# Two-layer transformer forward pass with several attention kinds and gated branches

A Trainium2 kernel in raw Bass, and a series of changes to it. Each change is traced through the code, then its result is given.

The kernel runs 256 rows of width 1024 through a chain of projections, attention heads, feed-forward layers and gated branches, with one instruction stream per engine and hand-written semaphores. SP streams the weight chunks into stages; ACT makes a high part of each chunk (`hi_done`), DVE the remainder (`lo_done`), and PE forms each product from three matmuls that accumulate in PSUM. Activations are transposed on PE into PSUM banks, copied out by ACT (`turn_hi`) and completed with their remainder by DVE (`turn_lo`). At the end DVE adds the last residual and multiplies by the gain in `row_g`, ACT sums the squares of each half, DVE adds the two sums, ACT takes the root, and DVE takes its reciprocal. DVE then scales columns 0:512 of `a2_out(t)` and ACT columns 512:1024, and SP stores each half after waiting on `rms_done` or `final_scaled`.

## The inputs

The reference program's inputs, by name, type and shape:

~~~text
x: float32 [1, 256, 1024]
ab_w_in: float32 [1, 1024, 1440]
ab_q_norm: float32 [1, 384]
ab_w_uq: float32 [1, 384, 768]
ab_kv_norm: float32 [1, 256]
ab_w_ukv: float32 [1, 256, 1024]
ab_sinks: float32 [1, 8]
ab_w_out: float32 [1, 1024, 1024]
cd_w_in: float32 [1, 1024, 3080]
cd_b_forget: float32 [1, 8]
cd_rel_bias: float32 [1, 320, 8]
cd_w_out: float32 [1, 1024, 1024]
ln1_g: float32 [2, 1024]
ln1_b: float32 [2, 1024]
ffn_w_gate: float32 [2, 1024, 2816]
ffn_w_up: float32 [2, 1024, 2816]
ffn_w_down: float32 [2, 2816, 1024]
ln2_g: float32 [2, 1024]
ln2_b: float32 [2, 1024]
mem_2: float32 [1, 256, 1024]
norm_g_2: float32 [1, 1024]
mem_norm_g_2: float32 [1, 1024]
final_norm_g_2: float32 [1024]
w_in_2: float32 [1, 1024, 9472]
w_mem_kv_2: float32 [1, 1024, 1024]
gmlp_ln_g_2: float32 [1, 768]
w_spatial_2: float32 [1, 6, 128, 128]
b_spatial_2: float32 [1, 6, 128]
w_branch_a_2: float32 [1, 768, 1024]
w_branch_b_2: float32 [1, 768, 1024]
w_branch_c_2: float32 [1, 512, 1024]
w_out_2: float32 [1, 1024, 1024]
~~~

## The kernel

This version passes the check below. Parts that the changes do not touch are left out, as marked.

~~~python
from collections import namedtuple
from contextlib import ExitStack
import numpy as np
import concourse.bass as bass
from concourse import mybir
F32 = mybir.dt.float32
F32R = mybir.dt.float32r
ACT = mybir.ActivationFunctionType
ALU = mybir.AluOpType
P = 128
TT = 2
S = TT * P
D = 1024
CH = 64
MASKED = -1e30
HALF_D = D // 2
MLA_H, MLA_NOPE, MLA_ROPE, MLA_V = 8, 64, 32, 64
MLA_D = MLA_NOPE + MLA_ROPE
Q_RANK, KV_RANK = 384, 256
SWA_H, SWA_KV, HD = 8, 2, 64
FOX_H = CK_H = 8
AB_W = Q_RANK + KV_RANK + MLA_ROPE + SWA_H * HD + 2 * SWA_KV * HD
CD_W = 3 * FOX_H * HD + FOX_H + 3 * CK_H * HD
FF = 2816
ALPHA = 4 ** 0.25
LN_EPS, RMS_EPS = 1e-5, 1e-6
REL, REL_PITCH = 320, 384
MOBA_H, XA_H, HD2 = 6, 4, 128
AW, BW, CW = MOBA_H * HD2, 6 * 128, XA_H * HD2
ROT2 = 16
NS = 4
SLOT = 1024
WS = 2 * NS
TAIL = 4
# ... lines 35 to 49 left out
GEMMS, CHUNKS = plan_gemms()
WIDE = [g.name for g in GEMMS.values() if g.n == D]
WIDTH = [g.kp * g.n for g in GEMMS.values() for _ in range(g.steps * g.kc // g.kp)]
# ... lines 53 to 60 left out
TURNS = plan_turns()
# ... lines 62 to 67 left out
AFTER_NORM = ("up0", "cd_in", "up1", "in_a")
# ... lines 69 to 87 left out
W_SLOT, FREED_BY = plan_slots()
# ... lines 89 to 100 left out
STAGE, STAGE_USE, STAGE_LAST = plan_stages()
LEAD = NS
# ... lines 103 to 107 left out
STREAMS = {"l0": (0, 16), "l1": (16, 32), "moba": (32, 38), "xa": (38, 42)}
L1_SLOTS = {11: 0, 12: 1, 13: 2, 14: 3, 15: 4, 16: 5, 17: 6, 18: 7, 20: 8, 21: 9, 22: 10, 25: 11, 26: 12, 27: 13}
def paired(h):
    return h < 8 or 16 <= h < 32
# ... lines 112 to 118 left out
MEM_K, MEM_V, TAB = 0, 1024, 2048
# ... lines 120 to 122 left out
EXTRA = 5120
ARENA = 14144
def view(base, offset, dims):
    return bass.AP(tensor=base.tensor, offset=base.offset + offset, ap=[base.ap[0]] + [list(d) for d in dims])
def build_program(nc, d, out):
    with ExitStack() as ctx:
        def sb(name, shape, dt=F32):
            return ctx.enter_context(nc.sbuf_tensor(name, shape, dt))
        def sem(name):
            return ctx.enter_context(nc.semaphore(name))
# ... lines 133 to 144 left out
        fox_rows = nc.dram_tensor("fox_rows", [FOX_H, S], F32, kind="Internal").ap()
# ... lines 146 to 169 left out
        psum = ctx.enter_context(nc.psum_tensor("psum", [P, 8, 512], F32))
        TURN_BANKS = {"cq": (2, 3), "ckv": (2, 3), "o0a": (0, 1), "o1a": (0, 1)}
        QK_BANK, LOGIT_BANK, PT_BANK, O_BANK = 4, 5, 6, 7
        def turn_bank(name, g):
            return psum[:, TURN_BANKS.get(name, (4, 5))[g % 2], :]
        def turn_parts(name, tiles):
            kc, g0 = TURNS[name]
            per = -(-kc // 4)
            return [(g0 + t * per + q, t, 4 * q, min(4, kc - 4 * q)) for t in tiles for q in range(per)]
# ... lines 179 to 195 left out
                                                           sem("cum_ready"), sem("cum_copied"))
        rel_ready, wsp_ready = sem("rel_ready"), sem("wsp_ready")
        fox_stored, fox_spread, fox_masked = sem("fox_stored"), sem("fox_spread"), sem("fox_masked")
        key_twice = sem("key_twice")
        vn_ready, mixed, gated_b = sem("vn_ready"), sem("mixed"), sem("gated_b")
        y_ready, stored, final_sum = sem("y_ready"), sem("stored"), sem("final_sum")
        gained, final_scaled = sem("gained"), sem("final_scaled")
        loads = ["x0", "x1", "ident", "mem_g", "mem", "gains", "rope", "swa", "masks", "heads", "ln0", "ln1", "ln2",
                 "ln3",
                 "rel", "cum", "norm_g", "gmlp_g", "final_g", "wsp", "bsp"]
        loaded = {n: sem(f"loaded_{n}") for n in loads}
        def cols(at, width):
            return arena[:, at:at + width]
        def region(at, width):
# ... lines 210 to 227 left out
        SWA_AT = Q_RANK + KV_RANK + MLA_ROPE
        SWA_GROUP = (2 + SWA_H // SWA_KV) * HD
        FOX_AT = FOX_H
        CK_AT = FOX_AT + 3 * FOX_H * HD
# ... lines 232 to 272 left out
        def w_hi(c, at, n):
            s = W_SLOT[c]
            return base_hi[:, s, at:at + n] if s < NS else extra_hi[:, s - NS, at:at + n]
        def w_lo(c, at, n):
            s = W_SLOT[c]
            return base_lo[:, s, at:at + n] if s < NS else extra_lo[:, s - NS, at:at + n]
# ... lines 279 to 281 left out
        def read(name, steps):
            u = GEMMS[name].u0 + steps - 1
            return acc_free[u % 2], TT * (u // 2 + 1)
        block = ctx.enter_context(nc.Block())
        @block.sync
        def _(sp):
            def load_x(t):
                sp.dma_start(x[:, t, :], d["x"][t * P:(t + 1) * P, :]).then_inc(loaded[f"x{t}"], 16)
            load_x(0)
            sp.dma_start(ident[:, :], d["ident"]).then_inc(loaded["ident"], 16)
            def load_chunk(g, n):
                c = g.c0 + n
                if STAGE_LAST[c] >= 0:
                    sp.wait_ge(lo_done, STAGE_LAST[c] + 1)
                sp.dma_start(stage_of(c, WIDTH[c]), d["w_" + g.name][n]).then_inc(staged[STAGE[c]], 16)
            for g in GEMMS.values():
                if g.name[:2] == "up":
                    users = GEMMS["ukv" if g.name == "up0" else "down0"]
                    sp.wait_ge(chunk_used, users.c0 + users.steps * users.kc // users.kp)
                if g.name == "up1":
                    sp.wait_ge(max_ready, 24)
                for n in range(g.steps * g.kc // g.kp):
                    load_chunk(g, n)
                    if g.c0 + n == 1:
                        load_x(1)
            for t in range(TT):
                for j in range(2):
                    cut = slice(j * 512, (j + 1) * 512)
                    sp.wait_ge(*((final_scaled, t + 1) if j else (rms_done, 10 + 2 * t)))
                    sp.dma_start(out[t * P:(t + 1) * P, cut], a2_out(t)[:, cut]).then_inc(stored, 16)
            sp.wait_ge(stored, 16 * 2 * TT)
        @block.gpsimd
        def _(pool):
            def load(name, dst, src):
                pool.dma_start(dst, src).then_inc(loaded[name], 16)
            def row(src, n):
                return bass.AP(tensor=src.tensor, offset=src.offset, ap=[[0, P], [1, n]])
            pool.memset(no_mask[:, :], 0.0).then_inc(constants_set, 1)
            pool.wait_ge(hi_done, 2)
            load("mem_g", row_g[:, :], row(d["mem_norm_g"], D))
            load("mem", mem_x, d["mem"].rearrange("(t p) n -> p t n", t=TT))
            load("gains", gains, row(d["gains"], Q_RANK + KV_RANK))
            load("heads", head_par[:, :, :].rearrange("p a h -> p (a h)"), row(d["head_par"], 16))
            pool.wait_ge(hi_done, 2 * NS)
            load("swa", table, d["swa"])
            load("rope", rope[:, :, :, :], d["rope"])
            pool.wait_ge(hi_done, 3 * NS)
            load("masks", masks[:, :, :], d["masks"])
            load("ln0", ln_par[:, :, :].rearrange("p a n -> p (a n)"),
# ... lines 331 to 333 left out
            load("wsp", wsp[:, :, :], d["wsp"])
            pool.wait_ge(loaded["wsp"], 16)
            pool.affine_select(out=wsp[:, :, :], in_=wsp[:, :, :], compare_op=ALU.is_ge, fill=0.0, base=0,
                               pattern=[[0, 6], [1, P]], channel_multiplier=-1).then_inc(wsp_ready, 1)
            pool.wait_ge(head_done, STREAMS["l0"][1])
            rel = d["rel"]
            for h in range(0, CK_H, 2):
                if h:
                    pool.wait_ge(pool_step, h)
                for at, keys in ((0, P), (P, S)):
                    load("rel", probs_t[:, :, at:at + keys],
                         bass.AP(tensor=rel.tensor, offset=h * REL_PITCH, ap=[[1, P], [REL_PITCH, 2], [1, keys]]))
                pool.wait_ge(loaded["rel"], 16 * (h + 2))
                for at, keys in ((0, P), (P, S)):
                    pool.tensor_scalar(table[:, h:h + 2, at:at + keys],
                                       view(probs_t[:, 0, 0:1], at + keys - 1, [[512, 2], [-1, keys]]),
                                       HD ** 0.5, None, ALU.mult).then_inc(pool_step, 1)
            pool.wait_ge(pool_step, CK_H)
            pool.memset(table[0:CH, :, CH:P], MASKED).then_inc(rel_ready, 1)
# ... lines 353 to 368 left out
            for k in range(1, 4):
                pool.wait_ge(x_ready, 2 * TT * k)
                if k == 1:
                    load("cum", cum_tri, d["cum"])
# ... lines 373 to 381 left out
        def _(pe):
            def turn(name, src, ready, tiles=range(TT)):
                for part in turn_parts(name, tiles):
                    turn_part(part, name, src, ready)
            def turn_tile(name, src, t, ready, count):
                for q, part in enumerate(turn_parts(name, [t])):
                    turn_part(part, name, tile_of(src), [(ready, count + q)])
            def turn_part(part, name, src, ready):
                g, t, k0, w = part
                for s, v in ready:
                    pe.wait_ge(s, v)
                if g >= 2:
                    pe.wait_ge(turn_lo, g - 1)
                for k in range(w):
                    last = pe.transpose(turn_bank(name, g)[:, k * P:(k + 1) * P], src(k0 + k, t), ident[:, :])
                last.then_inc(turned, 1)
            def step(g, j, hi, lo, k0=0, turned_by=None, between=None, second=None):
                u, cps = g.u0 + j, g.kc // g.kp
                pair = u % 2
                passes = [(t,) for t in range(TT)] if second else [tuple(range(TT))]
                for tiles in passes:
                    if second:
                        second(tiles[0])
                    if u >= 2:
                        pe.wait_ge(acc_free[pair], 2 * (u // 2) - (tiles == (0,)))
                    for m in range(cps):
                        n = j * cps + m
                        c = g.c0 + n
                        for kk in range(g.kp):
                            k = m * g.kp + kk
                            wh, wl = w_hi(c, kk * g.n, g.n), w_lo(c, kk * g.n, g.n)
                            for t in tiles:
                                turn_of = turned_by is not None and j == 0 and turned_at(turned_by, t, k)
                                acc = psum[:, 2 * pair + t, 0:g.n]
                                ah, al = hi[:, k0 + k, t * P:(t + 1) * P], lo[:, k0 + k, t * P:(t + 1) * P]
                                pe.wait_ge(hi_done, c + 1)
                                if turn_of:
                                    pe.wait_ge(turn_hi, turn_of)
                                pe.matmul(acc, ah, wh, start=(k == 0), stop=False)
                                pe.wait_ge(lo_done, c + 1)
                                pe.matmul(acc, ah, wl, start=False, stop=False)
                                if turn_of:
                                    pe.wait_ge(turn_lo, turn_of)
                                last = pe.matmul(acc, al, wh, start=False, stop=(k == g.kc - 1))
                        if tiles[-1] == 1:
                            last.then_inc(chunk_used, 1)
                            if between and n in between:
                                between[n]()
            def gemm(name, hi, lo, k0=0, turned_by=None, between=None, second=None, first=0):
                g = GEMMS[name]
                for j in range(first, g.steps):
                    step(g, j, hi, lo, k0, turned_by, between, second=second if j == 0 else None)
            def wide(name, hi, lo, turned_by, k0=0, between=None, head=0, second=None, first_turn=None):
                g = GEMMS[name]
                apart = not head and g.kc > TAIL
                if second is None:
                    pe.wait_ge(acc_free[g.u0 % 2], 2 * (g.u0 // 2))
                if isinstance(turned_by, tuple):
                    pe.wait_ge(turn_lo, turned_at(turned_by, 1, 0))
                spans = [(0, head)] if head else []
                spans += [(k, k + 1) for k in range(head, g.kc - TAIL)]
                if g.kc - TAIL >= head:
                    spans.append((g.kc - TAIL, g.kc))
                def products(k, t, halves):
                    c = g.c0 + k
                    turn_of = turned_at(turned_by, t, k)
# ... lines 448 to 498 left out
            def first_steps(name, turn_name, norm, between):
                g = GEMMS[name]
                cps = g.kc // g.kp
                def free(j, t):
                    u = g.u0 + j
                    pe.wait_ge(acc_free[u % 2], 2 * (u // 2) - 1 + t)
                def operands(j, t, k):
                    return (psum[:, 2 * ((g.u0 + j) % 2) + t, 0:g.n], g.c0 + j * cps + k // g.kp, k % g.kp * g.n,
                            xt_hi[:, k, t * P:(t + 1) * P], xt_lo[:, k, t * P:(t + 1) * P])
                def by_hi(j, t, chunks):
                    ks = range(chunks[0] * g.kp, (chunks[-1] + 1) * g.kp)
                    for k in ks:
                        acc, c, at, ah, al = operands(j, t, k)
                        pe.wait_ge(hi_done, c + 1)
                        pe.wait_ge(turn_hi, turned_at(turn_name, t, k))
                        pe.matmul(acc, ah, w_hi(c, at, g.n), start=(k == 0), stop=False)
                    for k in ks:
                        acc, c, at, ah, al = operands(j, t, k)
                        pe.wait_ge(turn_lo, turned_at(turn_name, t, k))
                        pe.matmul(acc, al, w_hi(c, at, g.n), start=False, stop=False)
                def by_lo(j, t, m):
# ... lines 520 to 528 left out
                turn_part(last, turn_name, tile_of(x), [(x_ready, 4 * norm + 2)])
                free(0, 0)
                by_hi(0, 0, (0, 1))
                by_hi(0, 0, (2, 3))
                free(1, 0)
                by_hi(1, 0, (0, 1, 2, 3))
                first, last = turn_parts(turn_name, [1])
                for m in range(cps):
                    by_lo(0, 0, m)
                    if m == 1:
                        turn_part(first, turn_name, tile_of(x), [(x_ready, 4 * norm + 3)])
                turn_part(last, turn_name, tile_of(x), [(x_ready, 4 * norm + 4)])
                free(0, 1)
                by_hi(0, 1, (0, 1))
                by_hi(0, 1, (2, 3))
                for m in range(cps):
                    by_lo(0, 1, m)
# ... lines 546 to 626 left out
                        last = pe.matmul(acc, qk_t[p0:p0 + hd.dim, b, t * P:(t + 1) * P],
                                         qk_t[p0:p0 + hd.dim, b, S:S + nk], start=True, stop=True)
                    last.then_inc(logits_ready, 1)
            def slots(stream, *numbers):
                return lambda: [slot(stream, s) for s in numbers]
            tile_of = lambda m, at=0: (lambda k, t: m[:, t, at + k * P:at + (k + 1) * P])
            pe.wait_ge(loaded["ident"], 16)
            def heads_banks(name):
                pe.wait_ge(turn_lo, TURNS[name][1])
            def turn_queries():
                pe.wait_ge(*read("ab_in", 2))
                turn("cq", tile_of(proj0), [(rms_done, 4)])
            gemm("ab_in", xt_hi, xt_lo, 0, "x0",
                 {7: lambda: turn("mem", tile_of(mem_x), [(rms_done, 1)], [0]),
                  8: lambda: turn("mem", tile_of(mem_x), [(rms_done, 2)], [1]),
                  9: turn_queries,
                  10: lambda: [heads_banks("cq"), slot("l0", 0), turn("ckv", tile_of(proj0, Q_RANK), [(rms_done, 6)])],
                  11: slots("l0", 1)},
                 second=lambda t: turn("x0", tile_of(x), [(loaded[f"x{t}"], 16)], [t]))
            pe.wait_ge(turn_lo, turned_at("ckv", 1, 1))
            gemm("uq", ht_hi, ht_lo, 8, "cq", {n: slots("l0", 2 + n) for n in range(3)})
            gemm("ukv", ht_hi, ht_lo, 11, "ckv", {n: slots("l0", 5 + n) for n in range(2)})
            gemm("mem_k", ht_hi, ht_lo, 0, None, {n: slots("l0", 7 + n) for n in range(4)})
            def first_results(name, src, heads, free):
                pe.wait_ge(*free)
                turn(name, tile_of(src), [(head_done, heads)])
# ... lines 653 to 665 left out
            def cumulate():
                pe.wait_ge(log_f_ready, 1)
                pe.wait_ge(loaded["cum"], 16)
                for t in range(TT):
                    last = pe.matmul(psum[0:FOX_H, O_BANK, 0:S], log_f[:, 3, t, :], cum_tri[:, t, :],
# ... lines 671 to 689 left out
            def mix(groups):
                for g in groups:
# ... lines 692 to 696 left out
                    pe.matmul(psum[:, PT_BANK + g % 2, 0:S].rearrange("p (t n) -> p t n", t=TT), wsp[:, g, :],
                              b2[:, :, BW + g * P:BW + (g + 1) * P], start=True, stop=True).then_inc(mixed, 1)
            gemm("in_c", xt_hi, xt_lo, 0, None,
                 {0: lambda: turn("a", tile_of(a2), [(head_done, 38)], [0]),
# ... lines 701 to 719 left out
        def _(act):
# ... lines 721 to 731 left out
            def split_to(c):
                while done["chunks"] < min(c, CHUNKS):
                    split_hi(done["chunks"])
                    done["chunks"] += 1
            def gemm(name, evacuate=None, between=None, after=()):
                g = GEMMS[name]
                cps = g.kc // g.kp
                for j in range(g.steps):
                    for n in range(j * cps, (j + 1) * cps):
                        done["due"] = ahead(g.c0 + n)
                        if evacuate is not None and n == (j + 1) * cps - 1:
                            for s, v in after if j == 0 else ():
                                act.wait_ge(s, v)
                            pair = (g.u0 + j) % 2
                            act.wait_ge(chunk_used, g.c0 + n + 1)
                            for t in range(TT):
                                evacuate(j, t, psum[:, 2 * pair + t, :]).then_inc(acc_free[pair], 1)
                        if between and n in between:
                            between[n]()
                        split_to(done["due"])
            def turn(name, hi, k0=0, tiles=range(TT)):
                for part in turn_parts(name, tiles):
                    turn_part(part, name, hi, k0)
            def turn_part(part, name, hi=xt_hi, k0=0):
                g, t, k, w = part
                act.wait_ge(turned, g + 1)
                act.copy(hi[:, k0 + k:k0 + k + w, t * P:(t + 1) * P],
                         turn_bank(name, g)[:, 0:w * P].rearrange("p (k n) -> p k n", k=w)).then_inc(turn_hi, 1)
            def turn_scaled(part, name="x2"):
                g, t, k, w = part
                act.wait_ge(loaded["norm_g"], 16)
                act.wait_ge(turned, g + 1)
                for n in range(w):
                    last = act.activation(xt_hi[:, k + n, t * P:(t + 1) * P], turn_bank(name, g)[:, n * P:(n + 1) * P],
                                          ACT.Copy, scale=norm_g[:, k + n:k + n + 1])
                last.then_inc(turn_hi, 1)
            def turn_hidden(layer, j, dst):
                name = f"h{layer}"
                g = TURNS[name][1] + j
                act.wait_ge(turned, g + 1)
                act.copy(dst, turn_bank(name, g).rearrange("p (k n) -> p k n", k=2)).then_inc(turn_hi, 1)
            def wide(name, between=None, beyond=0):
                g = GEMMS[name]
                for k in range(g.kc):
                    done["due"] = min(ahead(g.c0 + k), g.c0 + g.kc + beyond)
                    if between and k in between:
                        between[k]()
                    split_to(done["due"])
            def slot(stream, s):
                lo_h, hi_h = STREAMS[stream]
                h = lo_h + s - 2
                if lo_h <= h < hi_h:
                    hd = head_of(h)
                    w = 4 * P if hd.full else 3 * P
                    act.wait_ge(p_turned, h + 1)
                    if h >= 2:
                        act.wait_ge(pv_ready, h - 1)
                    act.copy(probs_t[:, h % 2, 0:w], psum[:, PT_BANK, 0:w]).then_inc(p_copied, 1)
                split_to(done["due"])
                h = lo_h + s - 1
                if lo_h <= h < hi_h:
                    hd = head_of(h)
                    n0, b = keys0(hd), h % 4
                    act.wait_ge(max_ready, h + 1)
                    if hd.sink is not None:
                        act.activation(soft[:, b, 3, :], soft[:, b, 1, :], ACT.Exp,
                                       bias=head_par[:, 0, hd.sink:hd.sink + 1])
                    for t in range(TT):
                        p = probs[:, h % 2, t * n0:t * n0 + (S if t else n0)]
                        last = act.activation(p, p, ACT.Exp, bias=soft[:, b, 1, t:t + 1],
                                              accum_out=soft[:, b, 2, t:t + 1])
                    last.then_inc(exp_ready, 1)
            def slots(stream, *numbers):
                return lambda: [slot(stream, s) for s in numbers]
            def rms(k, src, junk, n, ready, tiles=range(TT)):
                for t in tiles:
                    for s, v in ready(t) if callable(ready) else ready:
                        act.wait_ge(s, v)
                    settle(act.activation(junk, src(t), ACT.Square, accum_out=rms_st[:, k, 0, t:t + 1]))
                    act.activation(rms_st[:, k, 1, t:t + 1], rms_st[:, k, 0, t:t + 1], ACT.Sqrt, scale=1.0 / n,
                                   bias=eps[:, 1:2]).then_inc(rms_sd, 1)
            def deviation(k, t, which_eps=0):
                act.wait_ge(ln_var, TT * k + t + 1)
                act.activation(ln_st[:, k, 28 + t:29 + t], ln_st[:, k, 25 + 2 * t:26 + 2 * t], ACT.Sqrt,
                               bias=eps[:, which_eps:which_eps + 1]).then_inc(ln_sd, 1)
            def norm_and_turn(k, name):
                act.preload_act_table(ACT.Sqrt)
                deviation(k, 0)
                turn(name, xt_hi, 0, [0])
                split_to(done["chunks"] + NS)
                deviation(k, 1)
                turn(name, xt_hi, 0, [1])
            def copy_to(dst):
                return lambda j, t, acc: act.copy(*dst(j, t, acc))
            def up(layer):
                g = GEMMS[f"up{layer}"]
                cps = g.kc // g.kp
                act.preload_act_table(ACT.Silu)
                for j in range(g.steps):
# ... lines 831 to 834 left out
                    pair = (g.u0 + j) % 2
                    act.wait_ge(chunk_used, g.c0 + (j + 1) * cps)
                    for t in range(TT):
                        act.activation(u_tile[:, j % 2, t, :], psum[:, 2 * pair + t, 0:256], ACT.Silu
                                       ).then_inc(silu_ready, 1)
            def down(layer):
                wide(f"down{layer}", {1: lambda: turn_hidden(layer, 10, ht_hi[:, 20:22, :])}, TAIL)
            act.preload_act_table(ACT.Sqrt)
            turn("x0", xt_hi, 0, [0])
            split_to(NS)
            turn("x0", xt_hi, 0, [1])
            def memory_norm():
                act.wait_ge(constants_set, 3)
                rms(0, lambda t: mem_x[:, t, :], arena[:, Q0:Q0 + D], D, [(loaded["mem"], 16)])
            def low_rank_norms():
                rms(1, lambda t: proj0[:, t, 0:Q_RANK], arena[:, K0:K0 + Q_RANK], Q_RANK, [read("ab_in", 2)])
                rms(2, lambda t: proj0[:, t, Q_RANK:Q_RANK + KV_RANK], arena[:, K0:K0 + KV_RANK], KV_RANK, [])
            def first_slot():
                act.wait_ge(loaded["heads"], 16)
                slot("l0", 0)
            gemm("ab_in", copy_to(lambda j, t, acc: (proj0[:, t, j * 480:(j + 1) * 480], acc[:, 0:480])),
# ... lines 856 to 889 left out
            act.preload_act_table(ACT.Sqrt)
            deviation(3, 0)
            for part in turn_parts("x2", [0]):
                turn_scaled(part)
            h_junk = probs[:, :, :].rearrange("p b n -> p (b n)")
            rms(3, lambda t: x[:, t, :], h_junk, D, lambda t: [(x_ready, 14 + 2 * t)], [0])
            split_to(done["chunks"] + NS)
            deviation(3, 1)
            for part in turn_parts("x2", [1]):
                turn_scaled(part)
            rms(3, lambda t: x[:, t, :], h_junk, D, lambda t: [(x_ready, 14 + 2 * t)], [1])
            root = lambda t: rms_st[:, 3, 2, t:t + 1]
            act.wait_ge(rms_done, 8)
            def pieces(dst, gate_from):
                def evacuate(j, t, acc, n=512):
# ... lines 905 to 918 left out
            def gate(j, t, acc):
                return act.activation(sig[:, t, j * 512:(j + 1) * 512], acc, ACT.Sigmoid, scale=root(t))
            act.wait_ge(x_ready, 16)
            gemm("gate_a", gate, {s: slots("xa", s) for s in range(7)})
            gemm("branch_a", None, {0: lambda: turn("b", ht_hi, 6, [0]), 1: lambda: turn("b", ht_hi, 6, [1]),
# ... lines 924 to 935 left out
            for t in range(TT):
                for j, junk in enumerate((B2, B2 + 512)):
                    act.wait_ge(x_ready, 16 + 2 * t + j + 1)
                    act.activation(arena[:, junk:junk + 512], x[:, t, j * 512:(j + 1) * 512], ACT.Square,
                                   accum_out=rms_st[:, 4, j, t:t + 1]).then_inc(final_sum, 1)
                act.wait_ge(final_sum, 3 * t + 3)
                act.activation(rms_st[:, 4, 1, t:t + 1], rms_st[:, 4, 0, t:t + 1], ACT.Sqrt, scale=1.0 / D,
                               bias=eps[:, 1:2]).then_inc(rms_sd, 1)
                act.wait_ge(gained, 2 * t + 2)
                act.wait_ge(rms_done, 9 + 2 * t)
                half = a2_out(t)[:, 512:1024]
                act.activation(half, half, ACT.Copy, scale=rms_st[:, 4, 2, t:t + 1]).then_inc(final_scaled, 1)
        @block.vector
        def _(dve):
            done = {"chunks": 0, "steps": 0}
            def settle(ins):
                done["steps"] += 1
                ins.then_inc(dve_step, 1)
                dve.wait_ge(dve_step, done["steps"])
            def split_lo(c):
                w = WIDTH[c]
                dve.wait_ge(hi_done, c + 1)
                dve.tensor_tensor(w_lo(c, 0, w), stage_of(c, w), w_hi(c, 0, w).bitcast(F32), ALU.subtract
                                  ).then_inc(lo_done, 1)
            def split_to(c):
                while done["chunks"] < min(c, CHUNKS):
                    split_lo(done["chunks"])
                    done["chunks"] += 1
            def gemm(name, evacuate=None, between=None):
                g = GEMMS[name]
                cps = g.kc // g.kp
                for j in range(g.steps):
                    for n in range(j * cps, (j + 1) * cps):
                        if evacuate is not None and n == (j + 1) * cps - 1:
                            u = g.u0 + j
                            dve.wait_ge(chunk_used, g.c0 + n + 1)
                            for t in range(TT):
                                evacuate(j, t, psum[:, 2 * (u % 2) + t, 0:g.n], acc_free[u % 2],
                                         2 * (u // 2) + t + 1)
                        if between and n in between:
                            between[n]()
                        split_to(ahead(g.c0 + n))
            def turn(name, hi, lo, k0=0, tiles=range(TT)):
                for part in turn_parts(name, tiles):
                    turn_part(part, hi, lo, k0, name)
            def turn_part(part, hi, lo, k0, name):
                g, t, k, w = part
                dst = (slice(None), slice(k0 + k, k0 + k + w), slice(t * P, (t + 1) * P))
                dve.wait_ge(turn_hi, g + 1)
                if name == "x2":
                    for n in range(w):
                        dst = (slice(None), k + n, slice(t * P, (t + 1) * P))
                        last = dve.scalar_tensor_tensor(lo[dst], turn_bank(name, g)[:, n * P:(n + 1) * P],
                                                        norm_g[:, k + n:k + n + 1], hi[dst].bitcast(F32),
                                                        ALU.mult, ALU.subtract)
                    last.then_inc(turn_lo, 1)
                    return
                dve.tensor_tensor(lo[dst], turn_bank(name, g)[:, 0:w * P].rearrange("p (k n) -> p k n", k=w),
                                  hi[dst].bitcast(F32), ALU.subtract).then_inc(turn_lo, 1)
            def turn_hidden(layer, j, at):
                name = f"h{layer}"
                g = TURNS[name][1] + j
                dve.wait_ge(turn_hi, g + 1)
                dve.tensor_tensor(ht_lo[:, at, :], turn_bank(name, g).rearrange("p (k n) -> p k n", k=2),
                                  ht_hi[:, at, :].bitcast(F32), ALU.subtract).then_inc(turn_lo, 1)
            def wide(name, between=None, beyond=0):
                g = GEMMS[name]
                for k in range(g.kc):
                    if between and k in between:
                        between[k]()
                    split_to(min(ahead(g.c0 + k), g.c0 + g.kc + beyond))
            def halves(name, t, evacuate, which=range(2)):
                g = GEMMS[name]
                for j in which:
# ... lines 1010 to 1015 left out
            def slot(stream, s):
                lo_h, hi_h = STREAMS[stream]
                h = lo_h + s
                if lo_h <= h < hi_h and not (paired(h) and h % 2):
                    dim = P if paired(h) else head_of(h).dim
                    dve.wait_ge(qk_turned, turns_of(h))
                    if last_user(h) >= 0:
                        dve.wait_ge(logits_ready, last_user(h) + 1)
                    dve.tensor_copy(qk_t[0:dim, qk_buffer(h), :], psum[0:dim, QK_BANK, :]).then_inc(qk_copied, 1)
                h = lo_h + s - 3
                if lo_h <= h < hi_h:
                    hd = head_of(h)
                    dve.wait_ge(pv_ready, h + 1)
                    dv = hd.v(0).shape[-1]
                    for t in range(TT):
                        o, r = psum[:, O_BANK, t * dv:(t + 1) * dv], soft[:, h % 4, 4, t:t + 1]
                        if hd.gate is None:
                            last = dve.tensor_scalar(hd.out(t), o, r, None, ALU.mult)
                        else:
                            last = dve.scalar_tensor_tensor(hd.out(t), o, r, hd.gate(t), ALU.mult, ALU.mult)
                    last.then_inc(head_done, 1)
                h = lo_h + s - 2
                if lo_h <= h < hi_h:
                    hd = head_of(h)
                    b = h % 4
                    dve.wait_ge(exp_ready, h + 1)
                    if hd.sink is not None:
                        settle(dve.tensor_tensor(soft[:, b, 2, :], soft[:, b, 2, :], soft[:, b, 3, :], ALU.add))
                    settle(dve.reciprocal(soft[:, b, 4, :], soft[:, b, 2, :]))
                h = lo_h + s - 1
                if lo_h <= h < hi_h:
                    hd = head_of(h)
                    n0, b = keys0(hd), h % 4
                    if h == 16 or h == 20:
                        dve.wait_ge(fox_masked, 2 if h == 16 else 4)
                    if h == 24:
                        dve.wait_ge(rel_ready, 2)
                    dve.wait_ge(logits_ready, h + 1)
                    if h >= 2:
                        dve.wait_ge(p_turned, h - 1)
                    for t in range(TT):
                        at, nk = t * n0, S if t else n0
                        added = no_mask[:, 0:nk] if hd.mask is None else hd.mask[:, at:at + nk]
                        last = dve.tensor_tensor_reduce(probs[:, h % 2, at:at + nk], psum[:, LOGIT_BANK, at:at + nk],
                                                        added, hd.scale, -3e38, ALU.add, ALU.max,
                                                        soft[:, b, 0, t:t + 1])
                    settle(last)
                    if hd.sink is None:
                        last = dve.tensor_scalar(soft[:, b, 1, :], soft[:, b, 0, :], -1.0, None, ALU.mult)
                    else:
                        last = dve.tensor_scalar(soft[:, b, 1, :], soft[:, b, 0, :],
                                                 head_par[:, 0, hd.sink:hd.sink + 1], -1.0, ALU.max, ALU.mult)
                    last.then_inc(max_ready, 1)
            def slots(stream, *numbers):
                return lambda: [slot(stream, s) for s in numbers]
            def rms(k, src, dst, gain, tiles=range(TT)):
                for t in tiles:
                    dve.wait_ge(rms_sd, TT * k + t + 1)
                    settle(dve.reciprocal(rms_st[:, k, 2, t:t + 1], rms_st[:, k, 1, t:t + 1]))
                    dve.scalar_tensor_tensor(dst(t), src(t), rms_st[:, k, 2, t:t + 1], gain, ALU.mult, ALU.mult
                                             ).then_inc(rms_done, 1)
# ... lines 1077 to 1089 left out
            def sum_half(k, name, t, j):
                def evacuate(j, t, acc, freed, count):
                    part = x[:, t, j * 512:(j + 1) * 512]
                    dve.scalar_tensor_tensor(part, part, ALPHA, acc, ALU.mult, ALU.add).then_inc(freed, 1)
                    dve.wait_ge(freed, count)
                    settle(statistics(k, t, j, part))
                halves(name, t, evacuate, [j])
            def norm_tile(k, t):
                dve.wait_ge(loaded[f"ln{k}"], 16)
                r = ln_st[:, k, 30 + t:31 + t]
                for j in range(2):
# ... lines 1101 to 1106 left out
                    dve.scalar_tensor_tensor(part, part, r, ln_par[:, 1, j * 512:(j + 1) * 512],
                                             ALU.mult, ALU.add).then_inc(x_ready, 1)
            def norm_and_turn(k, projection, name):
                g = GEMMS[projection]
# ... lines 1111 to 1123 left out
            def rotate(a, b, cos, sin, tmp):
# ... lines 1125 to 1129 left out
                settle(dve.tensor_tensor(b, tmp(2), tmp(3), ALU.add))
            def angles(n, heads):
                return view(rope[:, n, :, :], 0, [[16, TT], [0, heads], [1, 16]])
            def up(layer):
# ... lines 1134 to 1136 left out
                for j in range(g.steps):
# ... lines 1138 to 1142 left out
                    for t in range(TT):
                        dve.wait_ge(silu_ready, silus + 2 * j + t + 1)
                        dve.tensor_tensor(h_tile[:, j % 2, t, :], u_tile[:, j % 2, t, :],
                                          psum[:, 2 * pair + t, 256:512], ALU.mult).then_inc(acc_free[pair], 1)
            def down(layer):
                wide(f"down{layer}", {1: lambda: turn_hidden(layer, 10, slice(20, 22))}, TAIL)
            dve.memset(eps[:, 0:1], LN_EPS).then_inc(constants_set, 1)
            dve.memset(eps[:, 1:2], RMS_EPS).then_inc(constants_set, 1)
            turn("x0", xt_hi, xt_lo, 0, [0])
            split_to(NS)
            turn("x0", xt_hi, xt_lo, 0, [1])
            def memory_norm():
                dve.wait_ge(loaded["mem_g"], 16)
                rms(0, lambda t: mem_x[:, t, :], lambda t: mem_x[:, t, :], row_g[:, :])
            def copy_key(g):
# ... lines 1158 to 1162 left out
            def first_slot():
                dve.wait_ge(loaded["swa"], 16)
                dve.wait_ge(loaded["heads"], 16)
                slot("l0", 0)
            def low_rank_norms():
                dve.wait_ge(loaded["gains"], 16)
                rms(1, lambda t: proj0[:, t, 0:Q_RANK], lambda t: proj0[:, t, 0:Q_RANK], gains[:, 0:Q_RANK])
                rms(2, lambda t: proj0[:, t, Q_RANK:Q_RANK + KV_RANK], lambda t: proj0[:, t, Q_RANK:Q_RANK + KV_RANK],
                    gains[:, Q_RANK:])
            def mla_keys():
                dve.wait_ge(loaded["rope"], 16)
                tmp = lambda n: arena[:, K0 + 512 + n * 64:K0 + 512 + n * 64 + TT * 16].rearrange(
                    "p (t h n) -> p t h n", t=TT, h=1)
# ... lines 1176 to 1194 left out
            gemm("ukv", None, {0: mla_queries, 1: slots("l0", 6)})
            dve.wait_ge(loaded["masks"], 16)
            gemm("mem_k", None, {n: slots("l0", 7 + n) for n in range(4)})
            gemm("mem_v", None, {0: slots("l0", 11), 1: lambda: [slot("l0", 12), turn("o0a", xt_hi, xt_lo)],
# ... lines 1199 to 1262 left out
            def gmlp_norm():
                dve.wait_ge(loaded["gmlp_g"], 16)
                for t in range(TT):
                    v = b2[:, t, BW:2 * BW]
# ... lines 1267 to 1282 left out
            def branch(n):
                def evacuate(j, t, acc, freed, count):
                    y, s = y2[:, t, j * 512:(j + 1) * 512], sig[:, t, j * 512:(j + 1) * 512]
                    dve.tensor_tensor(s if n else y, acc, s, ALU.mult).then_inc(freed, 1)
                    if n:
                        dve.wait_ge(freed, count)
# ... lines 1289 to 1307 left out
            wide("out")
            def last_residual(j, t, acc, freed, count):
                part = x[:, t, j * 512:(j + 1) * 512]
                dve.tensor_tensor(part, part, acc, ALU.add).then_inc(x_ready, 1)
            dve.wait_ge(loaded["final_g"], 16)
            for t in range(TT):
                for j in range(2):
                    cut = slice(j * 512, (j + 1) * 512)
                    halves("out", t, last_residual, [j])
                    dve.wait_ge(x_ready, 16 + 2 * t + j + 1)
                    dve.tensor_tensor(a2_out(t)[:, cut], x[:, t, cut], row_g[:, cut], ALU.mult).then_inc(gained, 1)
                dve.wait_ge(final_sum, 3 * t + 2)
                dve.tensor_tensor(rms_st[:, 4, 0, t:t + 1], rms_st[:, 4, 0, t:t + 1], rms_st[:, 4, 1, t:t + 1],
                                  ALU.add).then_inc(final_sum, 1)
                dve.wait_ge(rms_sd, TT * 4 + t + 1)
                root = rms_st[:, 4, 2, t:t + 1]
                dve.reciprocal(root, rms_st[:, 4, 1, t:t + 1]).then_inc(rms_done, 1)
                dve.wait_ge(gained, 2 * t + 2)
                dve.wait_ge(rms_done, 9 + 2 * t)
                half = a2_out(t)[:, 0:512]
                dve.tensor_scalar(half, half, root, None, ALU.mult).then_inc(rms_done, 1)
def chunks_of(w, name):
    g = GEMMS[name]
    w = w.reshape(g.kc // g.kp, g.kp, P, g.steps, g.n).transpose(3, 0, 2, 1, 4)
    return np.ascontiguousarray(w.reshape(-1, P, g.kp * g.n))
def shape_constants():
    q, k = np.arange(S)[:, None], np.arange(S)[None, :]
    by_chunk = np.where(k // CH <= q // CH, 0.0, MASKED)
    causal = np.where(k <= q, 0.0, MASKED)
    window = np.where((k // CH <= q // CH) & (k // CH >= q // CH - 2), 0.0, MASKED)
    def tiles(m):
        return np.concatenate([m[0:P, 0:P], m[P:S, :]], 1)
    slopes = np.exp2(-8.0 * np.arange(1, SWA_H + 1) / SWA_H)
# ... lines 1341 to 1350 left out
def kernel(**inputs):
# ... lines 1352 to 1389 left out
    d = {n: nc.dram_tensor(f"in_{n}", m.shape, mybir.dt.from_np(m.dtype), kind="ExternalInput").ap()
         for n, m in arrays.items()}
    out = nc.dram_tensor("out_x", (S, D), F32, kind="ExternalOutput").ap()
# ... lines 1393 to 1396 left out
~~~

## The check

Each version is built for the chip and then run in the instruction-level simulator with its race detector on. The run must end, and the outputs must be finite and agree with the reference within bounds. A version can fail by a data race (a PSUM bank conflict among them), a semaphore race, a deadlock, NaN or inf, wrong values, a read of memory that it has not written, or a refusal by the build. The simulator fills memory that was never written with NaN and refuses most reads of bytes that still belong to an earlier tile.

## Change 1, to the kernel above

~~~diff
--- before.py
+++ after.py
@@ -307,7 +307,7 @@
             for t in range(TT):
                 for j in range(2):
                     cut = slice(j * 512, (j + 1) * 512)
-                    sp.wait_ge(*((final_scaled, t + 1) if j else (rms_done, 10 + 2 * t)))
+                    sp.wait_ge(rms_done, 9 + 2 * t + j)
                     sp.dma_start(out[t * P:(t + 1) * P, cut], a2_out(t)[:, cut]).then_inc(stored, 16)
             sp.wait_ge(stored, 16 * 2 * TT)
         @block.gpsimd
~~~

The change makes the sync queue's two output stores per tile wait on `rms_done` at `9 + 2 * t + j`, where the second half waited on `final_scaled`. Two things are to be checked: whether `rms_done` at `9 + 2 * t` is reached only after `dve.tensor_scalar` has scaled columns 0:512, and whether `rms_done` at `10 + 2 * t` implies that ACT's scaling of columns 512:1024 has finished.

Four `rms` passes over two tiles leave `rms_done` at 8, and the tail adds two per tile, both on DVE. `dve.reciprocal(root, rms_st[:, 4, 1, t:t + 1])` brings it to `9 + 2 * t`. Only then come the waits on `gained` and `rms_done`, and `dve.tensor_scalar(half, half, root, None, ALU.mult)`, whose increment gives `10 + 2 * t`. SP's wait for `j` = 0 is now `9 + 2 * t`, so for tile 0 it opens at 9, on the reciprocal alone.

The store may then read columns 0:512 of `a2_out(0)` while `tensor_scalar` rewrites them in place. DVE waits on no `stored` count, so nothing orders that write against the DMA's read, and unscaled products can reach `out`.

For `j` = 1 the count `10 + 2 * t` reports DVE's work on columns 0:512. Columns 512:1024 are scaled by ACT's `act.activation(half, half, ACT.Copy, ...)`, which raises only `final_scaled`, and no line waits on that now. This store races as well, but SP issues the one of columns 0:512 first, and the ordering breaks there.

Verdict: it fails with a data race.

Result: the version failed with a data race.

~~~text
RaceCondition: Single-core race (core 0)
WRITE(arena) without proper synchronization with prior op READ(arena) that updates stored to 16, but this WRITE only waited on stored >= 0. The prior op is SDMA packets on HWDGE queue of SP (qSPDynamicHW) engines 0,1,2,3,4,5,6,7,8,9,10,11,12,13,14,15 (#302 on engine 0).
Prior Instruction I-654 :  SP DMACopy wait:S[rms_done]>=9 out=[dt.float32@out_x_set:[[1024, 128], [1, 512]]] in=[dt.float32@arena_set+2048:[[14144, 128], [1, 512]]] queue=qSPDynamicHW mode=Copy oob_is_err=True cce_op=AluOpType.bypass single_packet=False ant_dge_precooked=True  update:S[stored]+=16
[cut]
~~~

## Change 2, to the kernel above

This one passes the check and is taken as given; a later change starts from it.

~~~diff
--- before.py
+++ after.py
@@ -199,7 +199,6 @@
         key_twice = sem("key_twice")
         vn_ready, mixed, gated_b = sem("vn_ready"), sem("mixed"), sem("gated_b")
         y_ready, stored, final_sum = sem("y_ready"), sem("stored"), sem("final_sum")
-        gained, final_scaled = sem("gained"), sem("final_scaled")
         loads = ["x0", "x1", "ident", "mem_g", "mem", "gains", "rope", "swa", "masks", "heads", "ln0", "ln1", "ln2",
                  "ln3",
                  "rel", "cum", "norm_g", "gmlp_g", "final_g", "wsp", "bsp"]
@@ -307,7 +306,7 @@
             for t in range(TT):
                 for j in range(2):
                     cut = slice(j * 512, (j + 1) * 512)
-                    sp.wait_ge(*((final_scaled, t + 1) if j else (rms_done, 10 + 2 * t)))
+                    sp.wait_ge(rms_done, 9 + 2 * t + j)
                     sp.dma_start(out[t * P:(t + 1) * P, cut], a2_out(t)[:, cut]).then_inc(stored, 16)
             sp.wait_ge(stored, 16 * 2 * TT)
         @block.gpsimd
@@ -532,11 +531,10 @@
                 by_hi(0, 0, (2, 3))
                 free(1, 0)
                 by_hi(1, 0, (0, 1, 2, 3))
-                first, last = turn_parts(turn_name, [1])
                 for m in range(cps):
                     by_lo(0, 0, m)
-                    if m == 1:
-                        turn_part(first, turn_name, tile_of(x), [(x_ready, 4 * norm + 3)])
+                first, last = turn_parts(turn_name, [1])
+                turn_part(first, turn_name, tile_of(x), [(x_ready, 4 * norm + 3)])
                 turn_part(last, turn_name, tile_of(x), [(x_ready, 4 * norm + 4)])
                 free(0, 1)
                 by_hi(0, 1, (0, 1))
@@ -818,8 +816,9 @@
                 act.preload_act_table(ACT.Sqrt)
                 deviation(k, 0)
                 turn(name, xt_hi, 0, [0])
-                split_to(done["chunks"] + NS)
+                split_to(done["chunks"] + 2)
                 deviation(k, 1)
+                split_to(done["chunks"] + 2)
                 turn(name, xt_hi, 0, [1])
             def copy_to(dst):
                 return lambda j, t, acc: act.copy(*dst(j, t, acc))
@@ -893,8 +892,9 @@
                 turn_scaled(part)
             h_junk = probs[:, :, :].rearrange("p b n -> p (b n)")
             rms(3, lambda t: x[:, t, :], h_junk, D, lambda t: [(x_ready, 14 + 2 * t)], [0])
-            split_to(done["chunks"] + NS)
+            split_to(done["chunks"] + 2)
             deviation(3, 1)
+            split_to(done["chunks"] + 2)
             for part in turn_parts("x2", [1]):
                 turn_scaled(part)
             rms(3, lambda t: x[:, t, :], h_junk, D, lambda t: [(x_ready, 14 + 2 * t)], [1])
@@ -941,10 +941,6 @@
                 act.wait_ge(final_sum, 3 * t + 3)
                 act.activation(rms_st[:, 4, 1, t:t + 1], rms_st[:, 4, 0, t:t + 1], ACT.Sqrt, scale=1.0 / D,
                                bias=eps[:, 1:2]).then_inc(rms_sd, 1)
-                act.wait_ge(gained, 2 * t + 2)
-                act.wait_ge(rms_done, 9 + 2 * t)
-                half = a2_out(t)[:, 512:1024]
-                act.activation(half, half, ACT.Copy, scale=rms_st[:, 4, 2, t:t + 1]).then_inc(final_scaled, 1)
         @block.vector
         def _(dve):
             done = {"chunks": 0, "steps": 0}
@@ -1311,21 +1307,16 @@
                 dve.tensor_tensor(part, part, acc, ALU.add).then_inc(x_ready, 1)
             dve.wait_ge(loaded["final_g"], 16)
             for t in range(TT):
-                for j in range(2):
-                    cut = slice(j * 512, (j + 1) * 512)
-                    halves("out", t, last_residual, [j])
-                    dve.wait_ge(x_ready, 16 + 2 * t + j + 1)
-                    dve.tensor_tensor(a2_out(t)[:, cut], x[:, t, cut], row_g[:, cut], ALU.mult).then_inc(gained, 1)
+                halves("out", t, last_residual)
                 dve.wait_ge(final_sum, 3 * t + 2)
                 dve.tensor_tensor(rms_st[:, 4, 0, t:t + 1], rms_st[:, 4, 0, t:t + 1], rms_st[:, 4, 1, t:t + 1],
                                   ALU.add).then_inc(final_sum, 1)
                 dve.wait_ge(rms_sd, TT * 4 + t + 1)
-                root = rms_st[:, 4, 2, t:t + 1]
-                dve.reciprocal(root, rms_st[:, 4, 1, t:t + 1]).then_inc(rms_done, 1)
-                dve.wait_ge(gained, 2 * t + 2)
-                dve.wait_ge(rms_done, 9 + 2 * t)
-                half = a2_out(t)[:, 0:512]
-                dve.tensor_scalar(half, half, root, None, ALU.mult).then_inc(rms_done, 1)
+                settle(dve.reciprocal(rms_st[:, 4, 2, t:t + 1], rms_st[:, 4, 1, t:t + 1]))
+                for j in range(2):
+                    cut = slice(j * 512, (j + 1) * 512)
+                    dve.scalar_tensor_tensor(a2_out(t)[:, cut], x[:, t, cut], rms_st[:, 4, 2, t:t + 1],
+                                             row_g[:, cut], ALU.mult, ALU.mult).then_inc(rms_done, 1)
 def chunks_of(w, name):
     g = GEMMS[name]
     w = w.reshape(g.kc // g.kp, g.kp, P, g.steps, g.n).transpose(3, 0, 2, 1, 4)
~~~

## Change 3, on top of change 2

~~~diff
--- before.py
+++ after.py
@@ -284,10 +284,10 @@
         block = ctx.enter_context(nc.Block())
         @block.sync
         def _(sp):
-            def load_x(t):
-                sp.dma_start(x[:, t, :], d["x"][t * P:(t + 1) * P, :]).then_inc(loaded[f"x{t}"], 16)
-            load_x(0)
+            def load_x(t, at, n):
+                sp.dma_start(x[:, t, at:at + n], d["x"][t * P:(t + 1) * P, at:at + n]).then_inc(loaded[f"x{t}"], 16)
             sp.dma_start(ident[:, :], d["ident"]).then_inc(loaded["ident"], 16)
+            load_x(0, 0, HALF_D)
             def load_chunk(g, n):
                 c = g.c0 + n
                 if STAGE_LAST[c] >= 0:
@@ -301,8 +301,10 @@
                     sp.wait_ge(max_ready, 24)
                 for n in range(g.steps * g.kc // g.kp):
                     load_chunk(g, n)
-                    if g.c0 + n == 1:
-                        load_x(1)
+                    if g.c0 + n == 0:
+                        load_x(0, HALF_D, HALF_D)
+                    if g.c0 + n == NS - 1:
+                        load_x(1, 0, D)
             for t in range(TT):
                 for j in range(2):
                     cut = slice(j * 512, (j + 1) * 512)
@@ -394,7 +396,7 @@
                 for k in range(w):
                     last = pe.transpose(turn_bank(name, g)[:, k * P:(k + 1) * P], src(k0 + k, t), ident[:, :])
                 last.then_inc(turned, 1)
-            def step(g, j, hi, lo, k0=0, turned_by=None, between=None, second=None):
+            def step(g, j, hi, lo, k0=0, turned_by=None, between=None, second=None, late_part=None):
                 u, cps = g.u0 + j, g.kc // g.kp
                 pair = u % 2
                 passes = [(t,) for t in range(TT)] if second else [tuple(range(TT))]
@@ -406,6 +408,8 @@
                     for m in range(cps):
                         n = j * cps + m
                         c = g.c0 + n
+                        if late_part and tiles[0] == 0 and m == 1:
+                            late_part()
                         for kk in range(g.kp):
                             k = m * g.kp + kk
                             wh, wl = w_hi(c, kk * g.n, g.n), w_lo(c, kk * g.n, g.n)
@@ -426,10 +430,11 @@
                             last.then_inc(chunk_used, 1)
                             if between and n in between:
                                 between[n]()
-            def gemm(name, hi, lo, k0=0, turned_by=None, between=None, second=None, first=0):
+            def gemm(name, hi, lo, k0=0, turned_by=None, between=None, second=None, first=0, late_part=None):
                 g = GEMMS[name]
                 for j in range(first, g.steps):
-                    step(g, j, hi, lo, k0, turned_by, between, second=second if j == 0 else None)
+                    step(g, j, hi, lo, k0, turned_by, between, second=second if j == 0 else None,
+                         late_part=late_part if j == 0 else None)
             def wide(name, hi, lo, turned_by, k0=0, between=None, head=0, second=None, first_turn=None):
                 g = GEMMS[name]
                 apart = not head and g.kc > TAIL
@@ -628,19 +633,33 @@
             def slots(stream, *numbers):
                 return lambda: [slot(stream, s) for s in numbers]
             tile_of = lambda m, at=0: (lambda k, t: m[:, t, at + k * P:at + (k + 1) * P])
+            pe.wait_ge(constants_set, 3)
+            for _ in range(3):
+                pe.matmul(psum[:, O_BANK, 0:S], no_mask[:, 0:P], no_mask[:, :], start=True, stop=True)
             pe.wait_ge(loaded["ident"], 16)
             def heads_banks(name):
                 pe.wait_ge(turn_lo, TURNS[name][1])
             def turn_queries():
                 pe.wait_ge(*read("ab_in", 2))
                 turn("cq", tile_of(proj0), [(rms_done, 4)])
+            def keep_busy(n):
+                for _ in range(n):
+                    pe.matmul(psum[:, O_BANK, 0:S], no_mask[:, 0:P], no_mask[:, :], start=True, stop=True)
+            def first_input(t):
+                if t == 1:
+                    turn("x0", tile_of(x), [(loaded["x1"], 16)], [1])
+                    return
+                turn_part(turn_parts("x0", [0])[0], "x0", tile_of(x), [(loaded["x0"], 16)])
+                keep_busy(2)
+            def second_input():
+                turn_part(turn_parts("x0", [0])[1], "x0", tile_of(x), [(loaded["x0"], 32)])
             gemm("ab_in", xt_hi, xt_lo, 0, "x0",
                  {7: lambda: turn("mem", tile_of(mem_x), [(rms_done, 1)], [0]),
                   8: lambda: turn("mem", tile_of(mem_x), [(rms_done, 2)], [1]),
                   9: turn_queries,
                   10: lambda: [heads_banks("cq"), slot("l0", 0), turn("ckv", tile_of(proj0, Q_RANK), [(rms_done, 6)])],
                   11: slots("l0", 1)},
-                 second=lambda t: turn("x0", tile_of(x), [(loaded[f"x{t}"], 16)], [t]))
+                 second=first_input, late_part=second_input)
             pe.wait_ge(turn_lo, turned_at("ckv", 1, 1))
             gemm("uq", ht_hi, ht_lo, 8, "cq", {n: slots("l0", 2 + n) for n in range(3)})
             gemm("ukv", ht_hi, ht_lo, 11, "ckv", {n: slots("l0", 5 + n) for n in range(2)})
@@ -839,7 +858,10 @@
             def down(layer):
                 wide(f"down{layer}", {1: lambda: turn_hidden(layer, 10, ht_hi[:, 20:22, :])}, TAIL)
             act.preload_act_table(ACT.Sqrt)
-            turn("x0", xt_hi, 0, [0])
+            first, last = turn_parts("x0", [0])
+            turn_part(first, "x0")
+            split_to(1)
+            turn_part(last, "x0")
             split_to(NS)
             turn("x0", xt_hi, 0, [1])
             def memory_norm():
@@ -1144,7 +1166,10 @@
                 wide(f"down{layer}", {1: lambda: turn_hidden(layer, 10, slice(20, 22))}, TAIL)
             dve.memset(eps[:, 0:1], LN_EPS).then_inc(constants_set, 1)
             dve.memset(eps[:, 1:2], RMS_EPS).then_inc(constants_set, 1)
-            turn("x0", xt_hi, xt_lo, 0, [0])
+            first, last = turn_parts("x0", [0])
+            turn_part(first, xt_hi, xt_lo, 0, "x0")
+            split_to(1)
+            turn_part(last, xt_hi, xt_lo, 0, "x0")
             split_to(NS)
             turn("x0", xt_hi, xt_lo, 0, [1])
             def memory_norm():
~~~

The change loads `x0` in two halves, splits its turns around chunk 0, and adds PE matmuls on `no_mask` at the start. Two things are to be checked: whether `second_input`, called at `m == 1`, matches the ACT and DVE order around `split_to(1)`, and whether `loaded["x0"]` at 16 proves the first half landed when both loads may be in flight.

In the pass `tiles == (0,)` PE turns the first part of `x0`, multiplies chunk 0 at `m == 0`, and calls `second_input` at `m == 1`. ACT copies the first part, splits chunk 0 by `split_to(1)`, then waits for the last part; DVE has the same order. Chunk 0's products ask for `hi_done` and `lo_done` at 1 and for turns of the first part, all issued in front of the wait for the last part. The three orders agree.

`load_x(0, 0, HALF_D)` and `load_x(0, HALF_D, HALF_D)` both add 16 to `loaded["x0"]`. Between them SP issues chunk 0's load and waits on no `loaded["x0"]`, so both can be in flight. The Trainium skill's DMA page says that a DMA's 16 comes as separate increments from its engines, and that two DMAs in flight on one semaphore can fill a count together.

A 128-partition copy uses 16 engines, so 15 increments from the first load and one from the second make 16. PE's wait `(loaded["x0"], 16)` can pass with part of columns 0:512 not landed, and the transposes read stale bytes. The wait for 32 needs both loads and is sound; the wait for 16 names neither.

Verdict: it fails with a semaphore race.

Result: the version failed with a semaphore race.

~~~text
SemaphoreRace: PE (I-747) waits for semaphore $155 loaded_x0 >= 16, which can be met by SP (I-58) (incremented it to 16) and also by SP (I-60) (incremented it to 32): on hardware the wait may pass after either.
~~~

## Change 4, to the kernel above

~~~diff
--- before.py
+++ after.py
@@ -1320,12 +1320,11 @@
                 dve.tensor_tensor(rms_st[:, 4, 0, t:t + 1], rms_st[:, 4, 0, t:t + 1], rms_st[:, 4, 1, t:t + 1],
                                   ALU.add).then_inc(final_sum, 1)
                 dve.wait_ge(rms_sd, TT * 4 + t + 1)
-                root = rms_st[:, 4, 2, t:t + 1]
-                dve.reciprocal(root, rms_st[:, 4, 1, t:t + 1]).then_inc(rms_done, 1)
-                dve.wait_ge(gained, 2 * t + 2)
-                dve.wait_ge(rms_done, 9 + 2 * t)
-                half = a2_out(t)[:, 0:512]
-                dve.tensor_scalar(half, half, root, None, ALU.mult).then_inc(rms_done, 1)
+                settle(dve.reciprocal(rms_st[:, 4, 2, t:t + 1], rms_st[:, 4, 1, t:t + 1]))
+                for j in range(2):
+                    cut = slice(j * 512, (j + 1) * 512)
+                    dve.scalar_tensor_tensor(a2_out(t)[:, cut], x[:, t, cut], rms_st[:, 4, 2, t:t + 1],
+                                             row_g[:, cut], ALU.mult, ALU.mult).then_inc(rms_done, 1)
 def chunks_of(w, name):
     g = GEMMS[name]
     w = w.reshape(g.kc // g.kp, g.kp, P, g.steps, g.n).transpose(3, 0, 2, 1, 4)
~~~

The change has DVE compute both halves of `a2_out` from `x`, the root and `row_g`, leaving the `gained` products, ACT's scaling and SP's waits in place. Two things are to be checked: whether each store's wait covers the last write of its half, and whether ACT's `activation` on columns 512:1024 is ordered against DVE's new write there, with the root applied exactly once.

SP stores columns 0:512 after `rms_done` at `10 + 2 * t` and columns 512:1024 after `final_scaled` at `t + 1`. The reciprocal is now settled on `dve_step` and leaves `rms_done` alone; the two `scalar_tensor_tensor` writes raise it, `j` = 0 to `9 + 2 * t` and `j` = 1 to `10 + 2 * t`. The first store's wait thus covers both DVE writes. The second store's wait adds ACT's write of its half, and SP reaches it after the first wait, so both stores are ordered.

ACT still waits on `gained` at `2 * t + 2` and `rms_done` at `9 + 2 * t`, then scales `a2_out(t)[:, 512:1024]` in place. For tile 0 that is 9, which the write of columns 0:512 now supplies. DVE's write of columns 512:1024 gives 10, and ACT does not wait for it. ACT's `activation` can read those columns while DVE writes them: a data race on tile 0's second half.

A second fault lies in the values. DVE's new result already holds `x`, the root and `row_g`, so when ACT runs after it the root is applied twice. The unordered access is met first, because it occurs at ACT's read, ahead of any comparison of stored outputs.

Verdict: it fails with a data race.

Result: the version failed with a data race.

~~~text
RaceCondition: Single-core race (core 0)
READ(arena) without proper synchronization with prior op WRITE(arena) which is DVE instruction #980, but this READ is only synchronized with DVE instructions through #979.
Prior Instruction I-12047 : DVE TensorScalarPtr out=[dt.float32@arena_set+2560:[[14144, 128], [1, 512]]] in=[dt.float32@x_set+512:[[2048, 128], [1, 512]], dt.float32@rms_st_set+28:[[30, 128], [1, 1]], dt.float32@row_g_set+512:[[1024, 128], [1, 512]]] op0=AluOpType.mult reverse0=False op1=AluOpType.mult reverse1=False apply_transpose=False is_tensor_scalar_addr=False is_scalar_tensor_tensor=True is_tensor_tensor_scan=False negate_second_output=False  update:S[rms_done]++1
[cut]
~~~
